# A change to a kernel

A Trainium2 kernel in raw Bass. Each change is traced through the code before it is run; then its result is given, and at the end why.

## The inputs

From the reference program:

~~~python
D_MODEL = 1024
BATCH = 1
SEQ = 512
DEPTH = 2
GRID_W = 64
NA_HEADS = 4
NA_HEAD_DIM = 64
NA_KH = 8
NA_KW = 16
NA_QB = 16
MLA_HEADS = 4
MLA_Q_LORA = 256
MLA_KV_LORA = 128
MLA_NOPE = 64
MLA_ROPE = 32
MLA_V = 64
GQA_HEADS = 8
GQA_KV_HEADS = 2
GQA_HEAD_DIM = 64
N_BRANCHES = 3
FFN_HIDDEN = -(-8 * D_MODEL // (3 * 256)) * 256
Q_BLOCK = 128
ROPE_THETA = 10000.0
AXIAL_THETA = 10000.0
NORM_EPS = 1e-6
N_MOD = 6
DEPTH_2 = 1
CHUNK = 64
EPS = 1e-6
D_A = D_MODEL
CONV_A = 3
D_B = D_MODEL
LRU_HEADS = 16
LRU_BW = D_B // LRU_HEADS
CONV_B = 4
LRU_C = 8.0
D_C = D_MODEL
RWKV_HEAD = 64
RWKV_HEADS = D_C // RWKV_HEAD
R_W = 64
R_A = 64
R_V = 32
R_G = 128
LNX_EPS = RWKV_HEAD * 1e-5
D_FF = 4 * D_MODEL
N_BRANCH = 3
COLS_A = 3 * D_A
COLS_B = 2 * D_B
COLS_GATE = N_BRANCH * D_MODEL
COLS_C = 3 * D_C + R_W + R_A + R_G
N_IN = COLS_A + COLS_B + COLS_GATE + COLS_C
_drawn_inputs = setup_inputs
def setup_inputs(seed=0):
    out = dict(first_inputs(seed))
    for name, value in second_inputs(seed + 1).items():
        if name != "x":
            out[name + "_2"] = value
    return out
def setup_inputs(seed=0):
    import zlib
    import numpy as np
    out = dict(_drawn_inputs(seed))
    spreads = {}
    factors = {'norm_mix_g': 5.019,
     'na_rpb': 4.078,
     'mla_q_norm_g': 8.0,
     'mla_kv_norm_g': 7.279,
     'gqa_q_norm_g': 8.0,
     'gqa_k_norm_g': 8.0,
     'merge_b_2': 8.0,
     'lru_conv_b_2': 8.0,
     'lru_ba_2': 172.362,
     'lru_bi_2': 64.0,
     'rwkv_w2_2': 8.0,
     'rwkv_a0_2': 5.005,
     'rwkv_a2_2': 4.858,
     'rwkv_lnx_g_2': 4.56,
     'rwkv_lnx_b_2': 33.58}
    for name, (base, spread) in spreads.items():
        noise = np.random.default_rng([zlib.crc32(name.encode()), seed]).standard_normal(out[name].shape)
        drawn = base * np.exp(spread * noise) if base else spread * noise
        out[name] = __import__('jax').numpy.asarray(drawn.astype(out[name].dtype))
    for name, factor in factors.items():
        out[name] = (out[name] * factor).astype(out[name].dtype)
    return out
~~~

## The kernel

This version passes the check below. Parts that the changes do not touch are left out, as marked.

~~~python
from contextlib import ExitStack, contextmanager
import numpy as np
import concourse.bass as bass
from concourse import mybir
ALU = mybir.AluOpType
ACT = mybir.ActivationFunctionType
AX_X = mybir.AxisListType.X
F32 = mybir.dt.float32
F32R = mybir.dt.float32r
P = 128
S = 512
D = 1024
KD = D // P
DEPTH = 2
GRID = 64
SKEW = 127 + GRID - 1
FFN = 2816
KF = FFN // P
NMOD = 6
# ... lines 20 to 24 left out
T_B2 = DEPTH * T_LAYER
# ... lines 26 to 34 left out
def att_products():
    prods, slots = [], []
    def slot(tile, col=0, cols=1024):
        slots.append((tile, col, cols))
    def add(kind, n, steps, last=True):
        prods.append((kind, n, steps, len(slots) - 1, last))
# ... lines 41 to 46 left out
    for n, t in enumerate(IN_ORDER):
# ... lines 48 to 68 left out
    return prods, slots
PRODS, SLOTS = att_products()
PIDX = {(kind, n): p for p, (kind, n, _, _, _) in enumerate(PRODS)}
# ... lines 72 to 76 left out
def ends():
    out, at = [], []
    for s in range(STEPS_ATT):
        for n, count in enumerate(fills(s)):
# ... lines 81 to 95 left out
R_LAYER = 6
# ... lines 97 to 100 left out
G_GU, G_DOWN = G_OUT + KD, G_OUT + KD + 2 * KF
G_LAYER = G_DOWN + 3 * KD
G_B2 = DEPTH * G_LAYER
def mix_products():
    at = {kind: n for n, kind in enumerate(("xb", "k", "v", "r", "small", "ca", "gb", "g0", "xa", "ba", "g1", "g2"))}
    prods, slots = [], [(T_B2, 0, 1024), (T_B2 + 1, 0, 1024)]
    def full(kind, m):
        slots.append((T_B2 + 2 + T_M * m + at[kind], 0, 1024))
        prods.append((kind, m, KD, len(slots) - 1, True))
    def small(kinds, m, col):
        slots.append((T_B2 + 2 + T_M * m + at["small"], col, 256))
        for kind in kinds:
            prods.append((kind, m, 1, len(slots) - 1, kind == kinds[-1]))
# ... lines 114 to 126 left out
    return prods, slots
MIX, MIX_SLOTS = mix_products()
MIDX = {(kind, m): p for p, (kind, m, *_) in enumerate(MIX)}
# ... lines 130 to 134 left out
P_DOWN = P_GU + 2 * KF
P_LAYER = P_DOWN + KD
P_B2 = DEPTH * P_LAYER
# ... lines 138 to 141 left out
N_ADA = DEPTH * NMOD * KD
N_FIRST = 2 * KD
def modulation():
    due, after, starts, done = {}, [], {}, 0
# ... lines 146 to 153 left out
    left = N_ADA - N_FIRST - sum(n for _, n, _ in places)
    places += [(("gu", j), left * (j + 1) // KF - left * j // KF, G_GU + 2 * j) for j in range(KF)]
    for place, n, slot in places:
        due[place] = n
        after += [slot + 3] * n
    assert len(after) == N_ADA - N_FIRST
    for n in range(1, len(after)):
        after[n] = max(after[n], after[n - 1])
        if n > 1 and after[n - 2] == after[n]:
            after[n] += 1
# ... lines 164 to 173 stand in the diff
def ring_source(g):
    if g >= G_OUT2:
        return T_OUT2 + g - G_OUT2, 0, 1024
    if g >= G_B2:
        return MIX_SLOTS[g - G_B2]
    l, n = divmod(g, G_LAYER)
    if n >= G_OUT:
        return T_LAYER * l + T_OUT + n - G_OUT, 0, 1024
    tile, col, cols = SLOTS[n]
    return T_LAYER * l + tile, col, cols
# ... lines 184 to 194 left out
RW.insert(RW.index("X3") + 1, "MT")
RW.insert(RW.index("X4") + 1, "GB")
RW.insert(RW.index("X5") + 1, "GK")
RW.insert(RW.index("GK") + 1, "T11")
COPIES = ["off", "vtok", "x6", "t6", "btok", "ktok"]
ACC, SC, PT, OB, SUM = 0, 2, 4, 6, 7
SH_M, SC_M, G_M, SH_F, SC_F, G_F = (KD * i for i in range(NMOD))
V_MIX, V_FFN, V_CQ, V_CKV, V_GQ, V_GK, V_LAYER = 0, 8, 16, 18, 19, 20, 21
HALF_SWAP = list(range(16, 32)) + list(range(16))
class Count:
    def __init__(self, const=0, terms=()):
        self.const, self.terms = const, tuple(terms)
    def __add__(self, n):
        return Count(self.const + n, self.terms)
    def __sub__(self, n):
        return self + -n
    def at(self, var, coef):
        return Count(self.const, self.terms + ((var, coef),))
    def half(self):
        assert all(c % 2 == 0 for _, c in self.terms)
        return Count(self.const // 2, ((v, c // 2) for v, c in self.terms))
    def mod(self, n):
        assert all(c % n == 0 for _, c in self.terms)
        return self.const % n
    def value(self):
        out = self.const
        for v, c in self.terms:
            out = v * c + out
        return out
# ... lines 224 to 245 left out
def three_passes(mm, out, w_hi, w_lo, r_hi, r_lo, first, last):
    mm(out, w_hi, r_hi, start=first, stop=False)
    mm(out, w_hi, r_lo, start=False, stop=False)
    return mm(out, w_lo, r_hi, start=False, stop=last)
def build(nc, x, c, weights, ada_b, vec1, rpb, vec2_in, vecx_in, tables1, out):
    dram_bias = nc.dram_tensor("bias_rows", (DEPTH * 4 * 15, 127), F32, kind="Internal")
    dram_toeplitz = nc.dram_tensor("bias_toeplitz", (DEPTH * 4, GRID, 15, SKEW), F32, kind="Internal")
    with ExitStack() as ctx:
# ... lines 254 to 257 left out
        ps = ctx.enter_context(nc.psum_tensor("ps", [P, 8, S], F32))
        xT = sb("xT", [P, KD, S])
# ... lines 260 to 273 left out
        with region:
            mod = sb("mod", [P, DEPTH * NMOD * KD], into=region)
            adab = sb("adab", [P, DEPTH * NMOD * KD], into=region)
            vl = sb("vl", [P, DEPTH * V_LAYER], into=region)
# ... lines 278 to 280 left out
            colmask = sb("colmask", [P, GRID], into=region)
            cs = sb("cs", [P, D], into=region)
            with ExitStack() as r:
                oT = sb("oT", [P, 2, 8, S], F32R, into=r)
                with ExitStack() as r2:
# ... lines 286 to 295 left out
                    with ExitStack() as r3:
                        bias = sb("bias", [P, 4, 14, GRID], into=r3)
# ... lines 298 to 302 left out
                act_f = sb("act_f", [P, 2, KF, S], F32R, into=r)
                tg = sb("tg", [P, 2, S], into=r)
            with ExitStack() as r:
                rows = sb("rows", [DEPTH * 60, 127], into=r)
                ctanh = sb("ctanh", [P, D], into=r)
# ... lines 308 to 348 left out
        s_rows = sem("s_rows")
        s_pad = sem("s_pad")
        s_bias = sem("s_bias")
# ... lines 352 to 363 left out
        h_ready, full_ready, h_rounded = sem("h_ready"), sem("full_ready"), sem("h_rounded")
# ... lines 365 to 373 left out
        vec_done, act_done = sem("vec_done"), sem("act_done")
# ... lines 375 to 377 left out
        def evacuated(eng, p):
            eng.wait_ge(bank_free[p.mod(2)], ((p - p.mod(2)).half() + C_BANK + 1).value())
        def mixed(eng, kind, m):
# ... lines 381 to 384 left out
            else:
                eng.wait_ge(part_ready, PARTS * DEPTH + sum(not x[4] for x in MIX[:p + 1]))
        def mix_bank(kind, m):
            return (P_MIX + MIDX[kind, m]) % 2
        def mix_freed(eng, kind, m):
            evacuated(eng, Count(P_MIX + MIDX[kind, m]))
        block = ctx.enter_context(nc.Block())
        @block.sync
        def _(sp):
            sp.dma_start(cs[:], c.broadcast_to([P, D])).then_inc(s_c, 16)
            for r, (what, n) in enumerate(RAW):
                if r == RING:
                    for dst, src in ((xT, x), (adab, ada_b), (vl, vec1), (tab, tables1["axial"]), (vecx, vecx_in),
                                     (tabm, tables1["rope"]), (colmask, tables1["colmask"]), (ident, tables1["ident"]),
                                     (blk, tables1["blk"])):
                        sp.dma_start(dst[:], src).then_inc(s_in, 16)
                if r >= RING:
                    before, number = RAW[r - RING]
# ... lines 403 to 410 left out
            sp.dma_start(out, xT[:]).then_inc(s_out, 16)
# ... lines 412 to 431 left out
        def _(act):
            A = nc.scalar.activation
            done = Steps(act, act_done, {}, passed)
            act.wait_ge(s_pad, 1)
            act.dma_start(rows[:, 48:79], rpb).then_inc(s_rows, 16)
            act.wait_ge(s_rows, 16)
            act.dma_start(dram_bias.ap(), rows[:]).then_inc(s_rows, 16)
            act.wait_ge(s_c, 16)
            A(ctanh[:], cs[:], ACT.Tanh, scale=0.5).then_inc(cs_tanh, 1)
            act.wait_ge(s_rows, 32)
            def toeplitz(l):
                for lh in range(4 * l, 4 * l + 4):
                    act.dma_start(bass.AP(dram_toeplitz, GRID * 15 * SKEW * lh, [[SKEW, 15], [15 * SKEW + 1, GRID], [1, 127]]),
                                  bass.AP(dram_bias, 127 * 15 * lh, [[127, 15], [0, GRID], [1, 127]])).then_inc(s_rows, 16)
            toeplitz(0)
            act.wait_ge(s_in, 16 * 9)
            def square(src, q):
                act.wait_ge(sq_used, (q + (1 - 2 + C_UNIT)).value())
                A(sq[:, q.mod(2), :], src, ACT.Square).then_inc(sq_ready, 1)
            def root(q, r, width, eps=0):
                act.wait_ge(sq_used, (q + (1 + C_UNIT)).value())
                act.wait_ge(root_used, (r + 1).value())
                A(rt, ps[:, SUM, :], ACT.Sqrt, bias=epsb[:, eps:eps + 1], scale=1.0 / width).then_inc(root_ready, 1)
            logs = []
            def inverse_root(q, r, width, eps=0):
                act.wait_ge(sq_used, (q + (1 + C_UNIT)).value())
                A(rt, ps[:, SUM, :], ACT.Ln, bias=epsb[:, eps:eps + 1], scale=1.0 / width).then_inc(log_ready, 1)
                logs.append(r)
                act.wait_ge(log_ready, len(logs))
                act.wait_ge(root_used, (r + 1).value())
                A(rs, rt, ACT.Exp, scale=-0.5).then_inc(root_ready, 1)
            def round_h(H, shift):
                for k in range(KD):
                    full = (tmp, hf)[k % 2]
                    act.wait_ge(full_ready, H + k + 1)
                    A(hR[:, 0, k, :], full, ACT.Identity, bias=lm[:, shift + k:shift + k + 1]).then_inc(h_rounded, 1)
            def norm(q, r, p):
                for k in range(KD):
# ... lines 470 to 488 stand in the diff
                        act.wait_ge(tile_used, TI + slot + 1)
                    else:
                        act.wait_ge(part_ready, PARTS * l + sum(not x[4] for x in PRODS[:p + 1]))
                def turn(j):
                    _, tile, _ = TURNS[j]
                    act.wait_ge(vt_turned, 5 * l + j + 1)
                    if 32 * l + 8 * (j // 3) > 0:
                        act.wait_ge(pv_done, 32 * l + 8 * (j // 3))
                    A(vt[:, tile].rearrange("p a n -> p (a n)"), ps[:, PT + j % 2, :], ACT.Copy).then_inc(vt_copied, 1)
                def evacuate(p):
                    kind, n = PRODS[p][:2]
                    bank = ACC + (PR + p) % 2
                    src, freed = ps[:, bank, :], bank_free[(PR + p) % 2]
# ... lines 502 to 504 left out
                    if kind == "in":
                        if n in NORMS:
                            square(src, Count(Q + KD + NORMS[n]))
                        gain = {10: V_GQ, 11: V_GQ, 12: V_GQ, 13: V_GQ, 6: V_CQ, 7: V_CQ + 1}.get(n)
                        scale = 0.125 if n in (0, 1) else 1.0 if gain is None else lvec[:, gain:gain + 1]
                        A(pj[:, n, :], src, ACT.Copy, scale=scale).then_inc(freed, 1)
# ... lines 511 to 514 left out
                    elif kind == "v":
                        A(pj[:, (8, 16)[n], :], src, ACT.Copy).then_inc(freed, 1)
                    else:
                        j = GATES.index((kind, n))
                        if j >= 2:
                            other, m = GATES[j - 2]
                            evacuated(act, Count(PR + PIDX[BRANCH_OF[other], m]))
                        A(sg[:, j % 2, :], src, ACT.Tanh, scale=0.5).then_inc(freed, 1)
                def roots(t):
                    q, r = Q + KD + NORMS[t], R + ROOT_OF[t]
                    if t in (14, 8):
                        root(Count(q), Count(r), 64 if t == 14 else 128)
                        return
                    act.wait_ge(sq_used, q + 1 + C_UNIT)
                    act.wait_ge(root_used, r + 1)
                    if t == 7:
                        A(rt[:, 0:8], ps[:, SUM, 0:8], ACT.Sqrt, bias=epsb[:, 0:1], scale=1.0 / 64)
                        A(rt[:, 8:12], ps[:, SUM, 8:12], ACT.Sqrt, bias=epsb[:, 0:1], scale=1.0 / 256).then_inc(root_ready, 1)
                    else:
                        A(rt[:, 12:36], ps[:, SUM, 12:36], ACT.Sqrt, bias=epsb[:, 0:1], scale=1.0 / 64).then_inc(root_ready, 1)
                for p in range(FIRST):
                    evacuate(p)
                    if p in (2, 3):
                        turn(p - 2)
                for s in range(STEPS_ATT + 1):
                    U = 64 * l + 2 * s
                    if s > 0:
                        for h in range(2):
                            u = U - 2 + h
                            act.wait_ge(p_turned, u + 1)
                            act.wait_ge(pv_done, 32 * l + s - 1) if l + s > 1 else None
                            A(pT[:, h].rearrange("p a n -> p (a n)"), ps[:, PT + h, :], ACT.Copy).then_inc(p_copied, 1)
                    if s == STEPS_ATT:
                        break
                    for h in range(2):
# ... lines 550 to 554 left out
                        A(ps[:, SC + h, :], ps[:, SC + h, :], ACT.Exp, bias=nmax[:, h:h + 1], scale=scale,
# ... lines 556 to 561 left out
                        for p, _ in ENDS[s - 1]:
                            if PRODS[p][0] == "in" and PRODS[p][1] in ROOT_LAST:
                                roots(PRODS[p][1])
                for p in range(MERGED, P_OUT):
                    evacuate(p)
                norm(Count(Q + 16), Count(R + 5), Count(PR + P_OUT))
                round_h(2 * KD * l + KD, SH_F)
                with done.loop("gu", KF // 2) as i:
                    for j in range(2):
# ... lines 571 to 576 stand in the diff
                evacuated(act, Count(P_B2 - KD + k))
                square(xT[:, k, :], q)
                act.wait_ge(sq_used, (q + C_UNIT).value())
                A(sq[:, 1, :], xT[:, k, :], ACT.Square, scale=vecx[:, X_F1 + k:X_F1 + k + 1]).then_inc(sq_ready, 1)
            act.wait_ge(sq_used, Q0 + KD + C_UNIT)
            act.wait_ge(root_used, R0)
            A(rt, ps[:, SUM, :], ACT.Ln, bias=epsb[:, 0:1], scale=1.0 / D).then_inc(log_ready, 1)
            logs.append(R0 - 1)
            act.wait_ge(log_ready, len(logs))
# ... lines 586 to 588 left out
            A(hf, hf, ACT.Ln, bias=epsb[:, 0:1], scale=1.0 / D).then_inc(log_ready, 1)
# ... lines 590 to 592 left out
            round_h(H0, 0)
            for dst, src in ((vec2[:], vec2_in), (lev[:], tables1["levels"][:, LEVELS + 2:LEVELS + 4, :]),
                             (cm[0:64], tables1["levels"][0:64, :, 0:64]), (cm[64:P], tables1["levels"][64:P, :, 64:P])):
                act.dma_start(dst, src).then_inc(s_in2, 16)
# ... lines 597 to 630 left out
            def copy(m, what, dst, src):
                act.wait_ge(mat_out, len(COPIES) * m + COPIES.index(what) + 1)
                A(dst, src, ACT.Copy).then_inc(mat_in, 1)
# ... lines 634 to 643 left out
            for m in range(KD):
# ... lines 645 to 647 left out
                take("w", m, e1[:, :, 0:P], ACT.Tanh, bias=vec(half2, W_W0), scale=0.5)
                take("a", m, aB[:], ACT.Tanh, bias=vec(half2, W_A0), scale=0.5)
# ... lines 650 to 664 left out
                take("g0", m, sg2[:, 0, :], ACT.Tanh, bias=vec(half2, W_MB), scale=0.5)
                take("wa", m, sg2[:, 1, :], ACT.Tanh, bias=vec(half2, W_BA), scale=0.5)
                take("wi", m, sg2[:, 2, :], ACT.Tanh, bias=vec(half2, W_BI), scale=0.5)
# ... lines 668 to 687 left out
                square(yB[:], Count(Q0 + 9 + 2 * m))
                act.wait_ge(igate_used, m + 1)
                take("g1", m, sg2[:, 2, :], ACT.Tanh, bias=vec(half2, W_MB + 1), scale=0.5)
                act.wait_ge(agate_used, m + 1)
                take("g2", m, sg2[:, 0, :], ACT.Tanh, bias=vec(half2, W_MB + 2), scale=0.5)
                inverse_root(Count(Q0 + 9 + 2 * m), Count(R0 + 2 + 2 * m), 64, 2)
# ... lines 694 to 698 left out
            norm(Count(Q1), Count(R1), Count(P_OUT2))
            round_h(H0 + KD, 0)
# ... lines 701 to 706 left out
            norm(Count(Q1 + KD), Count(R1 + 1), Count(P_MLP + 24 * 2 - KD))
        @block.tensor
        def _(pe):
            MM = nc.tensor.matmul
            def claim(p):
                b = p.mod(2)
                pe.wait_ge(bank_free[b], ((p - b).half() + C_BANK).value())
                return ACC + b
            def weight(slot, part, col, width=P, rows=P):
                return wR[0:rows, slot, part, col:col + width]
            def need_tile(t):
                pe.wait_ge(tile_ready, (t + 1).value())
                return t.mod(RING)
            def product(t, p, r_hi, r_lo):
                slot, bank = need_tile(t), claim(p)
                for k in range(KD):
                    mm = three_passes(MM, ps[:, bank, :], weight(slot, 0, k * P), weight(slot, 1, k * P),
                                      r_hi(k), r_lo(k), k == 0, k == KD - 1)
                mm.then_inc(tile_used, 1)
            def h_hi(k):
# ... lines 727 to 740 stand in the diff
                pe.wait_ge(acc_ready, n)
                MM(ps[:, SUM, :], ones[:], tmp, start=True, stop=False)
            def last_sums(q):
                pe.wait_ge(sq_ready, (q + KD).value())
                MM(ps[:, SUM, :], ones[:], sq[:, (q + (KD - 1)).mod(2), :], start=False, stop=True).then_inc(sq_used, 1)
            def sum_squares(q, r, n, ones_):
                pe.wait_ge(root_used, (r + 1).value())
                for k in range(n):
                    pe.wait_ge(sq_ready, (q + (k + 1)).value())
                    MM(ps[:, SUM, :], ones_[:], sq[:, (q + k).mod(2), :], start=(k == 0), stop=(k == n - 1)
                       ).then_inc(sq_used, 1)
            def steps_of(t, p, ks, r_hi, r_lo, signal, col=0, width=P):
                slot, bank = need_tile(Count(t)), claim(Count(p))
                for n, k in enumerate(ks):
                    c = col + n * width if signal is tile_used or len(ks) > 1 else col
                    mm = three_passes(MM, ps[0:width, bank, :], weight(slot, 0, c, width), weight(slot, 1, c, width),
# ... lines 757 to 764 left out
            for l in range(DEPTH):
                Q, R, PR, TI = 24 * l, R_LAYER * l, P_LAYER * l, G_LAYER * l
                H = 2 * KD * l
                if l == 0:
                    sum_squares(Count(Q), Count(R), KD, ones)
                else:
                    last_sums(Count(Q))
                def dense(first, end):
                    for p in range(first, end):
                        kind, n, _, slot, last = PRODS[p]
                        t, signal = TI + slot, tile_used if last else part_ready
                        if kind == "in":
                            yield from steps_of(t, PR + p, range(KD), h_hi, h_lo, signal)
                        elif kind in ("ga", "gb", "gc"):
                            yield from steps_of(t, PR + p, range(KD), h_hi, h_lo, signal)
                        elif kind == "q":
                            pe.wait_ge(lat_ready, 3 * l + 3)
                            slot_, bank = need_tile(Count(t)), claim(Count(PR + p))
                            for k in range(2):
                                col = k * 192 + (n % 2) * 96
                                mm = three_passes(MM, ps[0:96, bank, :], weight(slot_, 0, col, 96), weight(slot_, 1, col, 96),
# ... lines 786 to 789 left out
                        elif kind == "k":
                            slot_, bank = need_tile(Count(t)), claim(Count(PR + p))
                            col = 64 * (n % 2)
                            three_passes(MM, ps[0:64, bank, :], weight(slot_, 0, col, 64), weight(slot_, 1, col, 64),
                                         oT[:, 0, 7, :], oT[:, 1, 7, :], True, True).then_inc(signal, 1)
                            yield
                        elif kind == "v":
                            slot_, bank = need_tile(Count(t)), claim(Count(PR + p))
                            three_passes(MM, ps[:, bank, :], weight(slot_, 0, n * P), weight(slot_, 1, n * P),
                                         oT[:, 0, 7, :], oT[:, 1, 7, :], True, True).then_inc(signal, 1)
                            yield
                        else:
                            pe.wait_ge(ot_used, 32 * l + {"na": GQA, "gqa": MLA, "mla": STEPS_ATT}[kind])
                            ks = {"na": (0, 1), "gqa": (4, 5, 6, 7), "mla": (2, 3)}[kind]
                            yield from steps_of(t, PR + p, ks, o_hi, o_lo, signal)
                def turn(j):
                    _, _, tile = TURNS[j]
                    evacuated(pe, Count(PR + {4: 0, 5: 1, 15: PIDX["in", 15], 8: PIDX["v", 0], 16: PIDX["v", 1]}[tile]))
# ... lines 808 to 813 left out
                def sum_tile(t):
                    q = Count(Q + KD + NORMS[t])
                    pe.wait_ge(root_ready, R + ROOT_OF[t])
                    pe.wait_ge(sq_ready, (q + 1).value())
                    src = sq[:, q.mod(2), :]
                    if t not in COMPACT:
                        MM(ps[:, SUM, :], (blk if t == 14 else ones)[:], src, start=True, stop=True).then_inc(sq_used, 1)
# ... lines 821 to 824 left out
                    for b in range(4):
                        out, cols = ps[:, SUM, col + n * b:col + n * b + n], slice(b * P, (b + 1) * P)
                        if t == 7:
                            MM(out, sq[:, (q - 1).mod(2), cols], ones[:, 0:1], start=True, stop=False)
                            mm = MM(out, src[:, cols], ones[:, 0:1], start=False, stop=True)
                        else:
                            mm = MM(out, src[:, cols], blk[:, 0:P:64], start=True, stop=True)
                    mm.then_inc(sq_used, 2 if t == 7 else 1)
                def scores(s):
                    b = s % 4
                    if s == NA:
                        evacuated(pe, Count(PR + 4))
                        evacuated(pe, Count(PR + 5))
                    elif GQA <= s < MLA and b == 0:
                        pe.wait_ge(rope_ready, 5 * l + (s - GQA) // 4 + 2)
                    elif s >= MLA and b == 0:
                        pe.wait_ge(mla_ready, 2 * l + (s - MLA) // 4 + 1)
                        for h in range(4):
                            evacuated(pe, Count(PR + PIDX["k", h]))
                    for h in range(2):
# ... lines 845 to 853 left out
                        MM(ps[:, SC + h, :], q, k, start=True, stop=True).then_inc(scores_ready, 1)
# ... lines 855 to 864 left out
                def times_v(s):
                    if 32 * l + s:
                        pe.wait_ge(ot_used, 32 * l + s)
                    pe.wait_ge(p_copied, 64 * l + 2 * s + 2)
                    tile = s // 4 if s < GQA else 2 if s < MLA else (s - MLA) // 4
                    for kb in range(4):
                        for h in range(2):
                            mm = MM(ps[64 * h:64 * h + 64, OB, 0:P], vt[:, tile, kb, 64 * h:64 * h + 64], pT[:, h, kb, :],
                                    start=(kb == 0), stop=(kb == 3))
                    mm.then_inc(pv_done, 1)
                work_left = dense(2, P_OUT)
# ... lines 876 to 882 stand in the diff
                        turn(p - 2)
                for s in range(STEPS_ATT):
                    f1, f2, f3 = fills(s)
                    scores(s)
                    if s:
                        turn_probs(s - 1)
                    fill(f1)
                    if s:
                        times_v(s - 1)
# ... lines 892 to 904 left out
                for u in range(KD):
                    slot, bank = need_tile(Count(TI + G_OUT + u)), claim(Count(PR + P_OUT + u))
                    for k in range(KD):
                        if u == KD - 1 and k == KD - 1:
                            first_sums(R + 5, 2 * l + 1)
                        if u == 0:
                            pe.wait_ge(mg_ready, KD * l + k + 2)
                        mm = three_passes(MM, ps[:, bank, :], weight(slot, 0, k * P), weight(slot, 1, k * P),
                                          mg[:, 0, k, :], mg[:, 1, k, :], k == 0, k == KD - 1)
                    mm.then_inc(tile_used, 1)
                last_sums(Count(Q + 16))
                pair_of_products((TI + G_GU, TI + G_GU + 1), PR + P_GU, H + KD)
                for u in range(2, 4):
                    product(Count(TI + G_GU + u), Count(PR + P_GU + u), h_hi, h_lo)
                pe.sem_inc(passed, 1)
                with pe.Fori(1, KF // 2) as i:
                    for u in range(4):
                        product(Count(TI + G_GU + u).at(i, 4), Count(PR + P_GU + u).at(i, 4), h_hi, h_lo)
                for u in range(KD):
                    bank = claim(Count(PR + P_DOWN + u))
                    for t in range(3):
                        if u == 0:
                            pe.wait_ge(act_ready, min(8 * t + 8, KF) + C_UNIT + KF * l)
                        slot = need_tile(Count(TI + G_DOWN + 3 * u + t))
                        for k in range(8 * t, min(8 * t + 8, KF)):
                            col = (k - 8 * t) * P
                            if u == KD - 1 and k == KF - 1:
                                first_sums(R_LAYER * (l + 1), 2 * (l + 1))
                                if l == DEPTH - 1:
                                    MM(ps[:, OB, :], ones[:], hf, start=True, stop=False)
                            mm = three_passes(MM, ps[:, bank, :], weight(slot, 0, col), weight(slot, 1, col),
                                              act_f[:, 0, k, :], act_f[:, 1, k, :], k == 0, k == KF - 1)
                        mm.then_inc(tile_used, 1)
            Q0, R0, H0 = 24 * DEPTH + KD, R_LAYER * DEPTH + 1, 2 * KD * DEPTH
            for j, bank in enumerate((SUM, OB)):
                pe.wait_ge(sq_ready, Q0 + KD - 1 + j)
                MM(ps[:, bank, :], ones[:], sq[:, j, :], start=False, stop=True).then_inc(sq_used, 1)
            pair_of_products((G_B2, G_B2 + 1), P_B2, H0)
            def mix_dense():
                for p, (kind, m, _, slot, last) in enumerate(MIX):
                    t, signal = G_B2 + slot, tile_used if last else part_ready
                    if kind in ("w", "a", "g", "wa", "wi"):
                        lo_, hi_, col, src = {"w": (0, 64, 0, xaR), "a": (64, P, 0, xaR), "g": (0, P, 1, xgR),
                                              "wa": (0, P, 0, uR), "wi": (0, P, 1, uR)}[kind]
                        slot_, bank = need_tile(Count(t)), claim(Count(P_MIX + p))
# ... lines 950 to 954 left out
                        three_passes(MM, ps[:, bank, :], w[0], w[1], src[lo_:hi_, 0, :], src[lo_:hi_, 1, :], True, True
                                     ).then_inc(signal, 1)
                        yield
                    else:
                        yield from steps_of(t, P_MIX + p, range(KD), h_hi, h_lo, signal)
# ... lines 960 to 970 left out
            def sum_tile(q, r):
                pe.wait_ge(root_ready, r)
                pe.wait_ge(sq_ready, q + 1)
                MM(ps[:, SUM, :], blk[:], sq[:, q % 2, :], start=True, stop=True).then_inc(sq_used, 1)
# ... lines 975 to 978 left out
            def blocks_of(left, right, bank):
                for cc in range(CH):
                    for half in range(2):
                        at = cc * P + 64 * half
                        for h in range(2):
                            rows_ = slice(64 * h, 64 * h + 64)
                            mm = MM(ps[64 * half:64 * half + 64, bank + h, 64 * cc:64 * cc + 64], left[rows_, at:at + 64],
                                    right[rows_, at:at + 64], start=True, stop=True)
                return mm
            def pairs(bank, left, right, halves=2):
                for cc in range(CH):
                    for h in range(2):
                        for half in range(halves):
                            rows_ = slice(64 * half, 64 * half + 64)
                            mm = MM(ps[rows_, bank, 256 * h + 64 * cc:256 * h + 64 * cc + 64], left[rows_, h, cc, :],
                                    right[rows_, h, cc, :], start=True, stop=True)
                return mm
            def whole(left, right):
                for cc in range(CH):
                    cols = slice(cc * P, (cc + 1) * P)
                    for h in range(2):
                        rows_ = slice(64 * h, 64 * h + 64)
                        mm = MM(ps[:, 5 + h, cols], left[rows_, cols], right[rows_, cols], start=True, stop=True)
                return mm
            def turn_tokens(bank, src):
                for cc in range(CH):
                    mm = nc.tensor.transpose(ps[:, bank, cc * P:(cc + 1) * P], src[:, cc * P:(cc + 1) * P], ident[:])
# ... lines 1006 to 1008 left out
            for m in range(KD):
# ... lines 1010 to 1015 left out
                for lv in range(1, LEVELS):
# ... lines 1017 to 1031 left out
                    elif lv == 2:
                        pe.wait_ge(yc_ready, m) if m else None
                        for cc in range(CH):
                            for h in range(2):
                                rows_ = slice(64 * h, 64 * h + 64)
                                mm = MM(ps[0:64, 5 + h, 64 * cc:64 * cc + 64], aB[rows_, cc * P:cc * P + 64],
# ... lines 1038 to 1042 left out
                        MM(ps[:, SUM, :], blk[:], bnB[:], start=True, stop=True).then_inc(bn_sum, 1)
# ... lines 1044 to 1053 left out
                for cc in range(CH):
                    for h in range(2):
                        mm = MM(ps[64:P, 2, 256 * h + 64 * cc:256 * h + 64 * cc + 64], off[0:64, h, cc, :], tt[0:64, 0, h, cc, :],
# ... lines 1057 to 1061 left out
                for cc in range(CH):
                    for h in range(2):
                        mm = MM(ps[0:64, 3, 256 * h + 64 * cc:256 * h + 64 * cc + 64], off[64:P, h, cc, :], mats["TT"][64:P, h, cc, 64:P],
# ... lines 1065 to 1071 left out
                for cc in range(CH):
                    old, cols = state[:, cc % 2, :], slice(cc * P, (cc + 1) * P)
                    for h in range(2):
                        mm = MM(ps[:, 2 + h, 0:64], mats["MT"][:, h, cc, :], vtok[:, cc, 64 * h:64 * h + 64], start=True,
# ... lines 1076 to 1078 left out
                    else:
                        pe.wait_ge(st_sb, 3 * m + cc)
                        for h in range(2):
                            rows_ = slice(64 * h, 64 * h + 64)
                            mm = MM(ps[:, 2 + h, 0:64], kkB[rows_, cols], old[rows_, :], start=False, stop=True)
                        mm.then_inc(u_psum, 1)
                    for h in range(2):
                        rows_ = slice(64 * h, 64 * h + 64)
                        if cc < CH - 1:
                            MM(ps[rows_, 6, 0:64], ktok[:, cc, rows_], vtok[:, cc, rows_], start=True, stop=False)
                    fill(1)
                    pe.wait_ge(u_sb, CH * m + cc + 1)
                    for h in range(2):
                        mm = MM(ps[:, 4, 64 * h:64 * h + 64], mats["TT"][:, h, cc, :], us[:, h, :], start=True, stop=True)
                    mm.then_inc(sa_psum, 1)
                    for h in range(2):
                        rows_ = slice(64 * h, 64 * h + 64)
                        MM(ps[rows_, 5, cols], vtok[:, cc, rows_], mats["GK"][:, h, cc, :], start=True, stop=False)
                        if cc:
                            MM(ps[rows_, 5, cols], old[rows_, :], rB[rows_, cols], start=False, stop=False)
                    fill(1)
                    pe.wait_ge(sa_sb, CH * m + cc + 1)
                    if cc < CH - 1:
                        for h in range(2):
                            rows_ = slice(64 * h, 64 * h + 64)
                            mm = MM(ps[rows_, 6, 0:64], btok[:, cc, rows_], sas[:, h, :], start=False, stop=True)
                        mm.then_inc(st_psum, 1)
                    for h in range(2):
                        rows_ = slice(64 * h, 64 * h + 64)
                        mm = MM(ps[rows_, 5, cols], sas[:, h, :], mats["GB"][:, h, cc, :], start=False, stop=True)
# ... lines 1109 to 1113 left out
                MM(ps[:, 6, :], blk[:], yB[:], start=True, stop=True).then_inc(mean_ready, 1)
# ... lines 1115 to 1120 left out
            def merge_steps(u, slot, bank, ks):
                for k in ks:
                    mm = three_passes(MM, ps[:, bank, :], weight(slot, 0, k * P), weight(slot, 1, k * P),
# ... lines 1124 to 1126 left out
            first = [(need_tile(Count(G_OUT2 + u)), claim(Count(P_OUT2 + u))) for u in range(2)]
# ... lines 1128 to 1133 left out
            for u in range(2, KD):
                slot, bank = need_tile(Count(G_OUT2 + u)), claim(Count(P_OUT2 + u))
                merge_steps(u, slot, bank, range(KD - 1))
                if u == KD - 1:
                    first_sums(R1, 2 * DEPTH + 1)
                merge_steps(u, slot, bank, range(KD - 1, KD)).then_inc(tile_used, 1)
            last_sums(Count(Q1))
            for hh in range(2):
                pair_of_products((G_MLP + 32 * hh, G_MLP + 32 * hh + 1), P_MLP + 24 * hh, H0 + KD)
                for u in range(2, 4):
                    product(Count(G_MLP + 32 * hh + u), Count(P_MLP + 24 * hh + u), h_hi, h_lo)
                pe.sem_inc(passed, 1)
                with pe.Fori(1, 4) as i:
                    for u in range(4):
                        product(Count(G_MLP + 32 * hh + u).at(i, 4), Count(P_MLP + 24 * hh + u).at(i, 4), h_hi, h_lo)
                for u in range(KD):
                        bank = claim(Count(P_MLP + 24 * hh + 16 + u))
                        for t in range(2):
                            if u == 0:
                                pe.wait_ge(mlp_ready, 8 * t + 8 + C_UNIT + 16 * hh)
                            slot = need_tile(Count(G_MLP + 32 * hh + 16 + 2 * u + t))
                            for k in range(8):
                                if hh and u == KD - 1 and t and k == 7:
                                    first_sums(R1 + 1, 2 * DEPTH + 2)
                                mm = three_passes(MM, ps[:, bank, :], weight(slot, 0, k * P), weight(slot, 1, k * P),
# ... lines 1159 to 1162 left out
        def _(dve):
            V = nc.vector
            v = Steps(dve, vec_done, STEPS, passed)
# ... lines 1166 to 1171 left out
            V.memset(rows[:], 0.0).then_inc(s_pad, 1)
            v(V.memset(ones[:], 1.0))
            for j, e in enumerate((EPS, 0.0, LNX_EPS)):
# ... lines 1175 to 1177 left out
                else:
                    ins.then_inc(s_pad, 1)
# ... lines 1180 to 1192 left out
            rows_done = modulate(0, N_FIRST)
# ... lines 1194 to 1212 left out
            def norm(H, scale, shift, inv=None):
                for k in range(KD + 1):
                    if k < KD:
                        if k >= 2:
                            dve.wait_ge(h_ready, H + k - 1)
                        V.scalar_tensor_tensor((tmp, hf)[k % 2], xT[:, k, :], gs[:, scale, k:k + 1], rs if inv is None else inv,
                                               ALU.mult, ALU.mult).then_inc(full_ready, 1)
                    if k == KD - 1:
                        dve.wait_ge(full_ready, H + KD)
                        dve.sem_inc(root_used, 1)
                    if k:
                        dve.wait_ge(h_rounded, H + k)
                        V.scalar_tensor_tensor(hR[:, 1, k - 1, :], (tmp, hf)[(k - 1) % 2], lm[:, shift + k - 1:shift + k], hR[:, 0, k - 1, :],
                                               ALU.add, ALU.subtract).then_inc(h_ready, 1)
            def residual(t, p, m, gate):
                dve.wait_ge(tile_used, (t + 1).value())
                xm = xT[:, m, :]
# ... lines 1230 to 1242 left out
            for l in range(DEPTH):
                Q, R, PR, TI = 24 * l, R_LAYER * l, P_LAYER * l, G_LAYER * l
                H = 2 * KD * l
                v(V.tensor_copy(lvec[:], vl[:, l * V_LAYER:(l + 1) * V_LAYER]))
                v.sync()
                take_modulation(l, 0, N_FIRST)
                take_gain(0, SC_M, V_MIX)
                take_root(Count(R))
                norm(H, 0, SH_M)
                dve.wait_ge(s_bias, 128 * l + 128)
                bv = bias[:].rearrange("p h j n -> p (h j) n")
                v(V.tensor_tensor(bv, bv, colmask[:].unsqueeze(1).broadcast_to([P, 56, GRID]), ALU.add))
                v.sync()
                def ended(p):
                    dve.wait_ge(tile_used, TI + PRODS[p][3] + 1)
                def post(p):
                    kind, m = PRODS[p][:2]
                    gate = GATES.index((GATE_OF[kind], m))
                    evacuated(dve, Count(PR + PIDX[GATE_OF[kind], m]))
                    ended(p)
                    b = (PR + p) % 2
# ... lines 1264 to 1269 left out
                    evacuated(dve, Count(PR + p))
# ... lines 1271 to 1280 left out
                def rope(t):
                    evacuated(dve, Count(PR + PIDX["in", t]))
# ... lines 1283 to 1290 left out
                def latent(t, dst):
                    evacuated(dve, Count(PR + PIDX["in", t]))
                    split(oT[:, 0, dst, :], oT[:, 1, dst, :], tmp if t == 8 else pj[:, t, :], lat_ready)
                def gk_root():
                    take_reciprocal(Count(R + 1))
                    evacuated(dve, Count(PR + PIDX["in", 14]))
                    v(V.scalar_tensor_tensor(pj[:, 14, :], pj[:, 14, :], lvec[:, V_GK:V_GK + 1], rs, ALU.mult, ALU.mult))
                    v.sync()
                def ckv_root():
                    take_reciprocal(Count(R + 2))
                    evacuated(dve, Count(PR + PIDX["in", 8]))
                    v(V.scalar_tensor_tensor(tmp, pj[:, 8, :], lvec[:, V_CKV:V_CKV + 1], rs, ALU.mult, ALU.mult))
                    v.sync()
                def q_root(r, at, end, factors):
                    dve.wait_ge(root_ready, R + r + 1)
                    V.reciprocal(rq[:, at:end], rt[:, at:end]).then_inc(root_used, 1)
                    dve.wait_ge(root_used, R + r + 2)
# ... lines 1308 to 1310 left out
                def kr_rope():
                    evacuated(dve, Count(PR + PIDX["in", 9]))
# ... lines 1313 to 1323 left out
                def q_rope(h):
                    evacuated(dve, Count(PR + PIDX["q", h]))
# ... lines 1326 to 1365 left out
                def maxima(s):
                    b = s % 4
                    for h in range(2):
                        u, src = 64 * l + 2 * s + h, ps[:, SC + h, :]
                        dve.wait_ge(scores_ready, u + 1)
                        if s < GQA:
                            bb = bias[:, 2 * (s // 4) + h, 6 - 2 * b:14 - 2 * b, :].rearrange("p j n -> p (j n)")
                            dve.sem_inc(passed, 1)
                            v(V.tensor_tensor_reduce(src, src, bb, 1.0, -3e38, ALU.add, ALU.max, accum_out=top[:, h:h + 1]))
                            v.sync()
                            V.tensor_scalar(nmax[:, h:h + 1], top[:, h:h + 1], -1.0, None, ALU.mult).then_inc(max_ready, 1)
                        else:
                            scale = (rq[:, (0, 12, 20, 28)[(s - GQA) // 4] + 2 * b + h:][:, 0:1] if s < MLA else rq[:, 8 + b:9 + b])
                            v(V.tensor_reduce(top[:, h:h + 1], src, AX_X, ALU.max, negate=True))
# ... lines 1380 to 1419 left out
                take_modulation(l, N_FIRST, NMOD * KD)
                take_gain(1, SC_F, V_FFN)
                for u in range(KD):
                    residual(Count(TI + G_OUT + u), Count(PR + P_OUT + u), u, G_M)
                    if u < KD - 1:
                        add_square(Count(Q + 16), u)
                for k in range(KD):
                    evacuated(dve, Count(PR + P_OUT + k))
                take_root(Count(R + 5))
                norm(H + KD, 1, SH_F)
                dve.wait_ge(h_ready, H + 2 * KD)
                for j in range(KF):
                    t, p = Count(TI + G_GU + 2 * j), Count(PR + P_GU + 2 * j)
                    dve.wait_ge(up_tanh, j + 1 + KF * l)
                    V.scalar_tensor_tensor(tmp, tg[:, j % 2, :], 1.0, ps[:, ACC, :], ALU.add, ALU.mult).then_inc(bank_free[0], 1)
                    evacuated(dve, p)
                    dve.wait_ge(tile_used, (t + 2).value())
                    V.scalar_tensor_tensor(hf, ps[:, ACC + 1, :], 0.5, tmp, ALU.mult, ALU.mult).then_inc(bank_free[1], 1)
                    evacuated(dve, p + 1)
# ... lines 1439 to 1442 left out
                def add_both(k):
                    for j, sum_ in enumerate((tmp, hf)):
                        q = Q + 24 + 2 * k + j
# ... lines 1446 to 1451 left out
                    dve.wait_ge(sq_used, Q + 24 + 2 * k + 2 + C_UNIT)
                    if k == KD - 2:
                        dve.sem_inc(acc_ready, 1)
                for u in range(KD):
                    residual(Count(TI + G_DOWN + 3 * u + 2), Count(PR + P_DOWN + u), u, G_F)
                    if u < KD - 1 and l < DEPTH - 1:
                        add_square(Count(Q + 24), u)
                    elif u < KD - 1:
                        add_both(u)
                for k in range(KD):
                    evacuated(dve, Count(PR + P_DOWN + k))
            Q0, R0, H0 = 24 * DEPTH + KD, R_LAYER * DEPTH + 1, 2 * KD * DEPTH
# ... lines 1464 to 1475 left out
            norm(H0, 0, 0, rt)
# ... lines 1477 to 1510 left out
            for j, dst in enumerate((kB, vB)):
                evacuated(dve, Count(P_B2 + j))
# ... lines 1513 to 1523 left out
            for k in range(KD):
                v(STT(xT[:, k, :], xT[:, k, :], vecx[:, X_F1 + k:X_F1 + k + 1], rs, ALU.mult, ALU.mult))
            v.sync()
            dve.sem_inc(root_used, 1)
            def masked(m, what, dst, src, mask, signal=True):
                dve.wait_ge(mat_ready, len(RW) * m + RW.index(what) + 1)
                ins = TT(dst, src, mask, ALU.mult)
# ... lines 1531 to 1537 left out
            def whole_mask(m, what, n):
                src = ps[:, 5:7, :].rearrange("p h (a n) -> p (h a) n", n=P)
                masked(m, what, eight(mats[what][:]), src, lev[:, n, :].unsqueeze(1).broadcast_to([P, 8, P]))
# ... lines 1541 to 1573 left out
            for m in range(KD):
# ... lines 1575 to 1610 left out
                for half in range(2):
                    rows_ = slice(64 * half, 64 * half + 64)
                    both = tt[rows_].rearrange("p t h a n -> p (t h a) n")
                    ins = TT(both, both, ident[rows_, 64 * half:64 * half + 64].unsqueeze(1).broadcast_to([64, 16, 64]), ALU.add)
                    if half:
# ... lines 1616 to 1622 left out
                for lv in range(1, LEVELS):
# ... lines 1624 to 1641 left out
                    src = ps[:, 3:5, :].rearrange("p t (b n) -> p t b n", n=64)
                    both = tt[:].rearrange("p t h a n -> p t (h a) n")
                    if lv < LEVELS - 1:
                        dve.wait_ge(mat_ready, len(RW) * m + RW.index("T%d" % lv) + 1)
                        TT(both, src, both, ALU.add).then_inc(mat_used, 1)
                    else:
                        dve.wait_ge(mat_ready, len(RW) * m + RW.index("T11") + 1)
                        TT(both[0:64, 0], src[0:64, 0], both[0:64, 0], ALU.add).then_inc(mat_used, 1)
                        dve.wait_ge(mat_ready, len(RW) * m + RW.index("T%d" % lv) + 1)
                        full = eight(mats["TT"][:])
                        v(TT(full[0:64, :, 0:64], src[0:64, 1], both[0:64, 1], ALU.add))
                        TT(full[64:P, :, 64:P], src[64:P, 1], both[64:P, 1], ALU.add).then_inc(mat_used, 1)
# ... lines 1654 to 1733 left out
            def plain_residual(t, p, m_):
                dve.wait_ge(tile_used, (t + 1).value())
                xm = xT[:, bass.ds(m_, 1), :].rearrange("p a n -> p (a n)") if not isinstance(m_, int) else xT[:, m_, :]
# ... lines 1737 to 1742 left out
            for k in range(KD):
                evacuated(dve, Count(P_OUT2 + k))
            take_root(Count(R1))
            norm(H0 + KD, 1, 0)
            v.sync()
            dve.wait_ge(h_ready, H0 + 2 * KD)
            for hh in range(2):
                with v.loop("mlp1", 4) as i:
                    for u in range(4):
# ... lines 1752 to 1754 left out
                        evacuated(dve, p)
# ... lines 1756 to 1765 left out
            for k in range(KD):
                STT(xT[:, k, :], xT[:, k, :], vecx[:, X_FIN + k:X_FIN + k + 1], rs, ALU.mult, ALU.mult).then_inc(fin_ready, 1)
# ... lines 1768 to 1828 left out
def constants(np):
# ... lines 1830 to 1839 left out
    half = np.arange(P) // 64
# ... lines 1841 to 1878 left out
~~~

## The check

Each version is built for the chip and then run in the instruction-level simulator with its race detector on. The run must end, and the outputs must be finite and agree with the reference within bounds. A version can fail by a data race, a semaphore race, a deadlock, NaN or inf, wrong values, a read of memory that it has not written, or a refusal by the build. The simulator fills memory that was never written with NaN and refuses most reads of bytes that still belong to an earlier tile.

## Change 1, to the kernel above

~~~diff
--- before.py
+++ after.py
@@ -164,10 +164,9 @@
     return due, after
 DUE, AFTER = modulation()
 RAW = [("mod", j) for j in range(N_FIRST)]
-RAW.insert(N_FIRST - 1, ("tile", 1))
-RAW.insert(N_FIRST - 3, ("tile", 0))
+RAW.insert(N_FIRST - 2, ("tile", 0))
 for g_ in range(G_USED):
-    if g_ > 1:
+    if g_:
         RAW.append(("tile", g_))
     RAW += [("mod", N_FIRST + n) for n, after_ in enumerate(AFTER) if after_ == g_]
 RAW_AT = {what: r for r, what in enumerate(RAW)}
@@ -470,19 +469,25 @@
                     evacuated(act, p + k)
                     square(xT[:, k, :], q + k)
                 inverse_root(q + (KD - 1), r, D)
-            act.wait_ge(s_pad, 2)
-            act.wait_ge(vec_done, 3)
-            for l in range(DEPTH):
-                Q, R, PR, TI = 24 * l, R_LAYER * l, P_LAYER * l, G_LAYER * l
-                norm(Count(Q), Count(R), Count(PR - KD))
-                round_h(2 * KD * l, SH_M)
+            def load_bias(l):
                 act.wait_ge(s_rows, 32 + 64 * (l + 1))
                 for half in range(2):
                     for h in range(4):
                         src = dram_toeplitz.ap()[l * 4 + h, :, 1 - half:15 - half, GRID - 1:127]
                         act.dma_start(bias[64 * half:64 * half + 64, h], src).then_inc(s_bias, 16)
+            act.wait_ge(s_pad, 2)
+            act.wait_ge(vec_done, 3)
+            for l in range(DEPTH):
+                Q, R, PR, TI = 24 * l, R_LAYER * l, P_LAYER * l, G_LAYER * l
+                for k in range(KD):
+                    evacuated(act, Count(PR - KD + k))
+                    square(xT[:, k, :], Count(Q + k))
+                    if l and k == 3:
+                        load_bias(l)
+                inverse_root(Count(Q + KD - 1), Count(R), D)
                 if l == 0:
-                    toeplitz(1)
+                    load_bias(l)
+                round_h(2 * KD * l, SH_M)
                 def ended(p):
                     slot, last = PRODS[p][3:]
                     if last:
@@ -571,6 +576,8 @@
                         act.wait_ge(act_ready, Count(j - 2 + C_UNIT + 1 + KF * l).at(i, 2).value())
                         act.wait_ge(tile_used, Count(TI + G_GU + 2 * j + 1).at(i, 4).value())
                         A(tg[:, j, :], ps[:, ACC, :], ACT.Tanh, scale=0.5).then_inc(up_tanh, 1)
+                if l == 0:
+                    toeplitz(1)
             Q0, R0, H0 = 24 * DEPTH + KD, R_LAYER * DEPTH + 1, 2 * KD * DEPTH
             for k in range(KD):
                 q = Count(Q0 - KD + 2 * k)
@@ -727,14 +734,19 @@
                 return hR[:, 0, k, :]
             def h_lo(k):
                 return hR[:, 1, k, :]
-            def pair_of_products(ts, p, H):
-                slots, banks = [need_tile(Count(t)) for t in ts], [claim(Count(p + j)) for j in range(2)]
-                for k in range(KD):
-                    pe.wait_ge(h_ready, H + k + 1)
-                    for j in range(2):
-                        mm = three_passes(MM, ps[:, banks[j], :], weight(slots[j], 0, k * P), weight(slots[j], 1, k * P),
-                                          h_hi(k), h_lo(k), k == 0, k == KD - 1)
-                        if k == KD - 1:
+            def pair_of_products(ts, p, H, lead=0):
+                slots, banks = {}, {}
+                for k in range(KD + lead):
+                    for j, kj in enumerate((k, k - lead)):
+                        if not 0 <= kj < KD:
+                            continue
+                        if kj == 0:
+                            slots[j], banks[j] = need_tile(Count(ts[j])), claim(Count(p + j))
+                        if j == 0:
+                            pe.wait_ge(h_ready, H + k + 1)
+                        mm = three_passes(MM, ps[:, banks[j], :], weight(slots[j], 0, kj * P), weight(slots[j], 1, kj * P),
+                                          h_hi(kj), h_lo(kj), kj == 0, kj == KD - 1)
+                        if kj == KD - 1:
                             mm.then_inc(tile_used, 1)
             def first_sums(r, n):
                 pe.wait_ge(root_used, r + 1)
@@ -876,7 +888,7 @@
                 def fill(n):
                     for _ in range(n):
                         next(work_left, None)
-                pair_of_products((TI, TI + 1), PR, H)
+                pair_of_products((TI, TI + 1), PR, H, 0 if l else 4)
                 for p in range(2, FIRST):
                     fill(8)
                     if p < 4:
~~~

### Trace

1. The diff in order, without judgement.
 - RAW order: `("tile", 0)` is now at index 14 and `("tile", 1)` follows all 16 first modulation entries. This touches the raw ring and the wR slots.
 - ACT: `load_bias(l)` holds the eight `bias` DMAs (`s_rows`, `s_bias`). `norm` at the layer head is inlined. For l=1 the load moves to k=3 of the squares, for l=0 to just after `inverse_root`.
 - ACT: `toeplitz(1)` moves behind the gate/up loop of layer 0 (`dram_toeplitz`, `s_rows`).
 - PE: `pair_of_products` gains `lead`, and slots and banks are claimed on first use.
 - PE: the layer head passes lead 4 for l=0 and 0 for l=1.

2. RAW order. Old indices: mods 0..12, tile 0 at 13, mods 13 and 14, tile 1 at 16, mod 15 at 17. New: mods 0..13, tile 0 at 14, mods 14 and 15 at 15 and 16, tile 1 at 17. `if g_:` appends tile 1 exactly once, and tile 0 is inserted exactly once. Tiles stay ascending and so do the mods, which is what the per-kind counts need. The later modulation entries carry `after` of at least `slot + 3` on the printed branch, so they stay behind. The body of `modulate` and the splitter are left out. Sync recycles an entry through `RAW[r - RING]`, derived from the list. No cycle appears: the first 16 mods no longer have tile 1 among them, and tile 1 needs only its ring entry.

3. PE at l=0, lead 4. For k=0, j=0: `need_tile(0)`, `claim(PR)`, `h_ready >= 1`; j=1 has kj=-4 and is skipped. At k=4, j=0 waits for `h_ready >= 5`, then j=1 has kj=0, claims tile 1 and the other bank, and reads h 0. At k=7, j=0 stops and increments `tile_used` to 1; j=1 uses kj=3. At k=8..11 only j=1 runs, with kj=4..7, and at k=11 `tile_used` becomes 2. Does j=1 read an h that is not ready? kj is at most k-4, which an earlier wait on the same queue covered, and kj=4..7 were waited for at k=4..7. Each bank has its own start at kj=0 and the two are different banks, so neither start clears the other's written bits.

4. Can the late claim of tile 1 stall what tile 0 needs? The producer of h is ACT and DVE (`h_rounded`, `h_ready`), and neither waits for tile 1 in `norm` or `round_h`. `evacuate(0)` waits for `tile_used >= TI+1`, met at k=7. This closes. With lead=0 (l=1, the feed-forward pair and the others), both j claim at k=0 and the order of products is the old one, except that the `h_ready` wait now follows tile 0's claim only.

5. `toeplitz` counts. `s_rows` is 32 after the pad and row writes. `toeplitz(0)` adds 4*16, to 96. `load_bias(0)` waits for 32+64=96, so all four DMAs have landed and nothing else is in flight on that semaphore. `toeplitz(1)` is issued after that and brings it to 160; `load_bias(1)` waits for 160. Full counts are the completion signal the Trainium skill's DMA page requires. Heads 4..7 of `dram_toeplitz` are disjoint from heads 0..3. `toeplitz(1)` stands outside the hardware loop, so it runs once.

6. The inlined norm. `evacuated(act, Count(PR - KD + k))`, `square(xT[:, k, :], Count(Q + k))` and `inverse_root(Count(Q + KD - 1), Count(R), D)` repeat the arguments of the former call. For l=0, `if l and k == 3` is false. The bias load follows `inverse_root`; its consumer waits for `s_bias >= 128`, eight DMAs of 16. Count and consumer agree.

7. The l=1 load. Which waits did the DMA lose? Formerly it came after `norm` and `round_h`. `inverse_root` waits for `sq_used` of the last square, incremented by PE's `last_sums`, issued after every down product. Matmuls complete in program order, so all reads of the down weights and of `act_f` were finished. Now the last relevant wait is `evacuated(act, Count(PR - KD + 3))`, that is down product u=3 of layer 0, freed by DVE's residual. Down products u=4..7 are not covered.

8. What do u=4..7 read? `act_f[:, 0, k, :]` and `act_f[:, 1, k, :]` for every k in 0..21, on all partitions, for each u. Does `bias` share bytes with it? In the allocation, `bias` lives in `r3`, inside `r2`, inside `r`. `act_f` is allocated in a second `r`, after the first `r` has closed. It therefore begins where `oT` began and covers 2*22*512*4 = 90,112 bytes per partition; `tg` adds 4,096.

9. Could `bias` lie wholly above `act_f`? It takes 4*14*64*4 = 14,336 bytes, so it would need an offset of 90,112 or more from the start of `oT` and an end at 104,448. Beside it stand `xT` 16 KiB, `hR` 32 KiB, one wR slot of 8 KiB and one raw entry of 4 KiB times RING, `sq` 4 KiB, `cs` 4 KiB, and `tmp`, `hf`, `rs`, `rt` at 2 KiB each if separate. With even two ring slots that is 48+24+16 = 88 KiB; adding 102 KiB gives 190 KiB against about 208 KiB usable on the SBUF page. The exact neighbours in `r2` are left out, and that sum does not exclude a layout with `bias` clear of `act_f`, so the overlap is only the likely reading of the printed nesting.

10. Is there another order between the DMA and PE? ACT's queue between the last gate/up trip and k=3 has `toeplitz(1)`, `evacuated` for u=0..3 and `square`'s waits on `sq_used`. `first_sums` stands inside u=7 at its last k and increments nothing, so it does not force completion of the full u=7. The accumulating form `add_square` keeps the first sums on DVE. The waits `square` makes at k=0..3 concern units no later than Q+1, before this norm's final sums. PE signals nothing to ACT that says u=7 is done. The DMA writes from HBM reach the bytes that u=4..7 still read.

11. WAR on the earlier `bias` reads: DVE `maxima` of layer 0 precede its residuals, so those are ordered. `act_f` writes by DVE in layer 0 also precede them. Only PE's reads remain open.

12. Weighing. The RAW order, the lead of 4 and the `s_rows` counts hold. The finding is the layer-1 bias load at k=3, which overwrites storage of `act_f` while down products 4..7 of layer 0 may read it. No wait orders the pair, so a race detector is expected to report it before any value is compared. The remaining doubt is the omitted allocation lines.

Verdict before the run: it fails with a data race (chance of passing: 20 in 100).

### Result

The version read memory that it had not written, or went out of bounds.

~~~text
RuntimeError: Attempt to read data for sbuf tensor act_f (id: 40) accessed memory that's potentially conflicting with
  - bias (line 254, 
~~~

## Trying a fix

Steps 7 to 10 found it: the message refuses a read of `act_f` (id 40) against `bias`; line 254 is given beside `bias`, where the text is cut. The likely read is down product 4 to 7. The load needs the last `sq_used`, which `inverse_root` already awaits.

~~~diff
--- before.py
+++ after.py
@@ -483,9 +483,6 @@
                     evacuated(act, Count(PR - KD + k))
                     square(xT[:, k, :], Count(Q + k))
-                    if l and k == 3:
-                        load_bias(l)
                 inverse_root(Count(Q + KD - 1), Count(R), D)
-                if l == 0:
-                    load_bias(l)
+                load_bias(l)
                 round_h(2 * KD * l, SH_M)
                 def ended(p):
~~~

The layer-1 load now follows the wait for `sq_used` of the last square, raised by `last_sums` behind all down products, so no read of `act_f` remains. It still precedes `round_h`, and layer 0 is unchanged. The counts stay at 160 for `s_rows` and 256 for `s_bias`. The load waits for nothing from `round_h`, so no cycle appears. A second fault in layer 1 or later could still be hidden, but the other parts held in the trace. Chance of passing: 88 in 100.

The patched version passed the check.

The pass confirms that `load_bias(l)` behind `inverse_root` removes the refusal and hides no second fault from the check; the patched version was not run on a chip. The patch cures the fault. It gives up the overlap of the layer-1 load with down products 4 to 7, and keeps the load ahead of `round_h`. The old place behind `round_h` would also be ordered. The sentence before the patch that the load "needs the last `sq_used`" is too strict. The load needs a wait that covers the end of down product 7. `evacuated(act, Count(PR - KD + k))` at k=7 is one already, if the left-out end of `residual` frees the bank: DVE's `residual` first waits for the `tile_used` of that product. No run tested the change's other hunks alone.

## Why change 1 failed

The rule that decides the case comes from the code's allocation and the message: a tensor that reuses bytes may be written only after the old tensor's last use, which here is a read. Before the change, `norm` stood ahead of the load, and its `inverse_root` waited for the `sq_used` that `last_sums` raises. PE issues that sum after every down product, and the Trainium skill's TensorE page says that matmuls complete in program order.

A chip can be harmed: in the failing version no wait holds the DMA back until those reads are over, so down products can multiply bias values. This was not run on a chip.

The trace in hindsight. Steps 7, 8 and 10 reached the cause, but step 12 chose the wrong report: "a race detector is expected to report it before any value is compared". It took an unordered pair to be named as a race. Here the pair uses two tensor names over the same bytes, and the check's own text says that the simulator refuses most reads of bytes that still belong to an earlier tile. Step 10 already had the write through `bias` beside the PE reads through `act_f`, which pointed to a refused read.

Step 9 leaned on a space estimate with an unseen RING and guessed neighbours. Its total of 190 KiB adds up, but it does not show the overlap. The nesting of `r3`, `r2` and `r` in step 8 was the stronger evidence, and the message settled it. Steps 2, 3 and 5 hold, and the patched version passed with the RAW order, the lead of 4 and the `s_rows` counts in place.

To carry over. When a load or any other write is moved earlier in a kernel whose scopes reuse SBUF, find the last use, read or write, of each tensor that may share its bytes and a wait that covers that use. If the pair bears two tensor names, expect this simulator's refusal of the read as well as a possible race report.
